# A change to a kernel

A Trainium2 kernel in Tile. Each change is traced through the code before it is run; then its result is given, and at the end why.

## The inputs

From the reference program:

~~~python
D_MODEL = 2048
BATCH = 1
SEQ = 256
DEPTH = 2
DEC_BATCH = 8
DEC_SEQ = 1
PAST_LEN = 1024
PAGE_SIZE = 128
D_MIX = D_MODEL
EPS = 1e-6
ATT_HEAD_DIM = 64
ATT_HEADS = D_MIX // (4 * ATT_HEAD_DIM)
ATT_KV_HEADS = max(1, ATT_HEADS // 4)
ATT_GROUP = ATT_HEADS // ATT_KV_HEADS
D_ATT = ATT_HEADS * ATT_HEAD_DIM
WINDOW = 128
ROPE_THETA = 500000.0
ROPE_DIM = ATT_HEAD_DIM // 4
SSM_HEAD_DIM = 64
SSM_HEADS = D_MIX // (2 * SSM_HEAD_DIM)
D_SSM = SSM_HEADS * SSM_HEAD_DIM
SSM_GROUPS = 2
D_STATE = 128
CONV_WIDTH = 4
CONV_DIM = D_SSM + 2 * SSM_GROUPS * D_STATE
SSM_CHUNK = 128
MLSTM_HEADS = 4
MLSTM_HEAD_DIM = D_MIX // (4 * MLSTM_HEADS)
D_MLSTM = MLSTM_HEADS * MLSTM_HEAD_DIM
MLSTM_CHUNK = 128
D_FF = 4 * D_MODEL
IN_WIDTH = D_ATT + 2 * ATT_KV_HEADS * ATT_HEAD_DIM + D_SSM + CONV_DIM + SSM_HEADS + 4 * D_MLSTM + 2 * MLSTM_HEADS
kernel_name = 'hybrid_swa_ssd_mlstm_step'
~~~

The reference program's inputs, by name, type and shape:

~~~text
x_prompt: float32 [1, 256, 2048]
x_sample: float32 [8, 1, 2048]
cache_swa_k: float32 [2, 8, 128, 2, 64]
cache_swa_v: float32 [2, 8, 128, 2, 64]
state_conv: float32 [2, 8, 3, 1536]
state_ssm: float32 [2, 8, 16, 64, 128]
state_mlstm_C: float32 [2, 8, 4, 128, 128]
state_mlstm_n: float32 [2, 8, 4, 128]
state_mlstm_m: float32 [2, 8, 4]
w_norm_mix: float32 [2, 2048]
w_in: float32 [2, 2048, 5400]
attn_sinks: float32 [2, 2, 4]
conv_w: float32 [2, 4, 1536]
conv_b: float32 [2, 1536]
dt_bias: float32 [2, 16]
a_log: float32 [2, 16]
d_skip: float32 [2, 16]
w_norm_ssm: float32 [2, 1024]
igate_b: float32 [2, 4]
fgate_b: float32 [2, 4]
w_norm_mlstm: float32 [2, 512]
w_out: float32 [2, 2048, 2048]
w_norm_mlp: float32 [2, 2048]
w_up: float32 [2, 2048, 8192]
w_down: float32 [2, 8192, 2048]
w_norm_final: float32 [2048]
~~~

## The kernel

This version passes the check below. Parts that the changes do not touch are left out, as marked.

~~~python
from contextlib import ExitStack
import numpy as np
import concourse.bass as bass
from concourse import mybir
from concourse._compat import with_exitstack
F32 = mybir.dt.float32
F32R = mybir.dt.float32r
BF16 = mybir.dt.bfloat16
I32 = mybir.dt.int32
AF = mybir.ActivationFunctionType
ALU = mybir.AluOpType
AX = mybir.AxisListType
PSUM = bass.MemoryType.PSUM
L = 2
P = 128
T = 264
NS = 8
# ... lines 18 to 23 left out
C_ID, C_COS, C_SIN, C_SEL, C_MLO, C_MUP, C_SS, C_SV, C_SK, C_N = 0, 128, 392, 656, 720, 848, 976, 984, 992, 1000
BUDGET = 1.7
class Half:
    def __init__(self, src, rhs, first, last, done, need=()):
        self.src, self.rhs, self.first, self.last, self.done, self.need = src, rhs, first, last, done, need
@with_exitstack
def trunk(ctx, tc, I, O):
    nc = tc.nc
    vec, act, pool, pe = nc.vector, nc.scalar, nc.gpsimd, nc.tensor
    tt, stt, ts = vec.tensor_tensor, vec.scalar_tensor_tensor, vec.tensor_scalar
    ptt = pool.tensor_tensor
    A = act.activation
    MUL, ADD, SUB, MAX, MIN = ALU.mult, ALU.add, ALU.subtract, ALU.max, ALU.min
    cp = ctx.enter_context(tc.tile_pool(name="cp", bufs=1))
# ... lines 38 to 40 left out
    def st(shape, tag, dt=F32, bufs=1):
        return sp.tile(list(shape), dt, name=tag, tag=tag, bufs=bufs)
    def acc_tile():
        return ps.tile([P, T], F32, name="acc", tag="acc", bufs=2)
    def sg_tile(shape):
        return ps.tile(shape, F32, name="sg", tag="sg", bufs=2)
    def ms_tile(shape):
        return ps.tile(shape, F32, name="ms", tag="ms", bufs=4)
    def ra_tile(shape=(P, T)):
        return st(shape, "ra", bufs=3)
    def ac_tile(shape=(P, T)):
        return st(shape, "ac", bufs=3)
    def eA(shape):
        return st(shape, "eA", bufs=2)
    def eB(shape):
        return st(shape, "eB", bufs=2)
# ... lines 57 to 60 left out
    active = []
    evacs = []
    later_ = []
    def setf(name):
        flags[name] = slot[0]
    def ok(name, lag=1):
        return name in flags and slot[0] >= flags[name] + lag
    def wait(*names, lag=1):
        while not all(ok(n, lag) for n in names):
            yield 0.0
# ... lines 71 to 77 left out
    def run_tasks():
        spent = 0.0
        for g in list(active):
            try:
                spent += next(g)
            except StopIteration:
                active.remove(g)
            if spent > BUDGET:
                break
    def run_evacs():
        while evacs:
            fn, need = evacs[0]
            if not all(ok(n) for n in need):
                return
            evacs.pop(0)
# ... lines 93 to 96 left out
        run_later()
        run_tasks()
    xt = cp.tile([P, KB, T], F32, name="xt")
    cst = cp.tile([P, C_SEL], F32, name="cst")
# ... lines 101 to 107 stand in the diff
    ones = cp.tile([P, P], F32, name="ones")
    zeros = cp.tile([64, P], F32, name="zeros")
    sgn = cp.tile([P, 1], F32, name="sgn")
    pool.memset(ones, 1.0)
    warm = st((P, 1), "coef")
    A(out=warm, in_=ones[:, 0:1], func=AF.Exp)
    pool.memset(zeros, 0.0)
    pool.memset(sgn, 1.0)
    pool.memset(sgn[32:64], -1.0)
    identb = cp.tile([P, P], BF16, name="identb")
    maskb = cp.tile([P, 2, P], BF16, name="maskb")
    sel = cp.tile([P, 64], F32R, name="sel")
# ... lines 120 to 122 left out
    ssq = cp.tile([P, T], F32, name="ssq")
    rb = cp.tile([P, T], F32, name="rb")
    UU = [(uh[:, k], ul[:, k]) for k in range(KB)]
    def split(hi, lo, src):
        act.copy(out=hi, in_=src)
# ... lines 128 to 137 stand in the diff
    def square(total, src, first, eng=None):
        f = eng or ptt
        if first:
            f(out=total, in0=src, in1=src, op=MUL)
        else:
            sq = st((P, T), "sqt")
# ... lines 144 to 165 stand in the diff
        RB = "rb" + n_ + "a"
        R, S, M_ = slice(0, 64), slice(0, 32), slice(32, 64)
        lo, hi = slice(0, 64), slice(64, 128)
        t_ = {}
        def setup():
            hv = t_["hv"] = st((P, 60), "hv")
            pool.tensor_scalar(out=hv, in0=V[:, V_CW:V_CW + 60], scalar1=0.5, scalar2=None, op0=MUL)
            coef = t_["coef"] = st((P, 1), "coef")
            A(out=coef, in_=V[:, V_AL:V_AL + 1], func=AF.Exp)
# ... lines 175 to 186 stand in the diff
        def gates(acc):
            G = t_["G"] = st((P, 12, T), "m3")
            graw = G[:, 0]
            tt(out=graw, in0=acc, in1=rb, op=MUL)
            active.insert(0, gates_rows(G))
        def gates_rows(G):
# ... lines 193 to 196 left out
            ts(out=v2, in0=graw[R], scalar1=gb[R], scalar2=sgn[R], op0=ADD, op1=MUL)
            stt(out=nab, in0=v2, scalar=-1.0, in1=v2, op0=MUL, op1=MIN)
            A(out=ex, in_=nab, func=AF.Exp)
            yield 0.6
            ts(out=dn, in0=ex, scalar1=2.0, scalar2=None, op0=ADD)
# ... lines 202 to 206 left out
            ts(out=pl, in0=z2, scalar1=1.0 / 17, scalar2=None, op0=MUL)
            for d in (15, 13):
                stt(out=pl, in0=pl, scalar=1.0 / d, in1=z2, op0=ADD, op1=MUL)
            yield 1.7
            for d in (11, 9, 7, 5, 3):
                stt(out=pl, in0=pl, scalar=1.0 / d, in1=z2, op0=ADD, op1=MUL)
            yield 1.7
            stt(out=lg, in0=pl, scalar=1.0, in1=z, op0=ADD, op1=MUL)
            ts(out=rl, in0=v2, scalar1=0.0, scalar2=None, op0=MAX)
            stt(out=spl, in0=lg, scalar=2.0, in1=rl, op0=MUL, op1=ADD)
            ts(out=dA, in0=spl, scalar1=coef[R], scalar2=None, op0=MUL)
            yield 1.1
            for c in range(2):
# ... lines 220 to 225 stand in the diff
            tt(out=e, in0=itg, in1=abM, op=SUB)
            yield 1.5
            sm = st((P, 8), "sm")
# ... lines 229 to 237 left out
            A(out=emt[M_], in_=mt, func=AF.Exp, scale=-1.0)
            yield 1.5
            Ra = t_["Ra"] = st((P, 256), "Ra", F32R)
            vec.tensor_copy(out=Ra[S], in_=abS[:, 0:256])
            ts(out=Ra[M_], in0=M[:, 0:256], scalar1=-1.0, scalar2=None, op0=MUL)
            tt(out=Ra[64:96], in0=abS[:, 0:256], in1=Ra[S].bitcast(F32), op=SUB)
            stt(out=Ra[96:128], in0=M[:, 0:256], scalar=-1.0, in1=Ra[M_].bitcast(F32), op0=MUL, op1=SUB)
            Rf = G[R, 1, 0:152]
            ea = G[S, 9]
            A(out=ea, in_=abS, func=AF.Exp)
            A(out=Rf[M_, 24:152], in_=M[:, P:256], func=AF.Exp, scale=-1.0, bias=mprev)
# ... lines 249 to 264 left out
            for c in range(2):
                cs = slice(c * P, c * P + P)
                A(out=wk[:, cs], in_=abS[:, cs], func=AF.Exp, scale=-1.0, bias=abS[:, c * P + 127:c * P + 128])
                ts(out=sm[M_, 1 + c:2 + c], in0=M[:, c * P + 127:c * P + 128], scalar1=-1.0, scalar2=None, op0=MUL)
                A(out=Q[M_, 1, cs], in_=e[:, cs], func=AF.Exp, bias=sm[M_, 1 + c:2 + c])
            yield 1.5
            Rb = t_["Rb"] = st((P, 152), "Rb", F32R)
            vec.tensor_copy(out=Rb[R], in_=Rf)
            tt(out=Rb[64:128], in0=Rf, in1=Rb[R].bitcast(F32), op=SUB)
# ... lines 274 to 277 left out
            pool.tensor_scalar(out=eal[S], in0=ident[S, 0:16], scalar1=ea[:, 255:256], scalar2=None, op0=MUL)
            yield 0.9
            yield 0.0
            qps = ms_tile([P, 4, P])
            for i in range(2):
                for c in range(2):
                    pe.transpose(qps[:, i * 2 + c], Q[:, i, c * P:c * P + P], ident)
            qc = t_["qc"] = st((P, 2, P), "qc")
            q2c = t_["q2c"] = st((P, 2, P), "q2c")
            act.copy(out=qc, in_=qps[:, 0:2])
            act.copy(out=q2c, in_=qps[:, 2:4])
            EX = t_["EX"] = st((P, 8, 16), "EX")
# ... lines 290 to 296 stand in the diff
            pe.matmul(xp, lhsT=ones, rhs=eal, start=True, stop=True)
            dec = t_["dec"] = st((P, 16), "dec")
            act.copy(out=dec, in_=xp)
            for h0 in (0, 2):
                xp = ms_tile([P, 2, 152])
                for h in range(2):
                    pe.matmul(xp[:, h], lhsT=sel[:, 32 + h0 + h:33 + h0 + h].to_broadcast([P, P]), rhs=Rb, start=True, stop=True)
                act.copy(out=EG[:, h0:h0 + 2], in_=xp)
            setf("cols" + n_)
            yield 0.3
        swap = [8, 9, 10, 11, 12, 13, 14, 15, 0, 1, 2, 3, 4, 5, 6, 7] + list(range(16, 32))
        def rope(acc, dsts, fl):
            x = ra_tile()
            tt(out=x, in0=acc, in1=rb, op=MUL)
            w = ac_tile()
# ... lines 312 to 328 left out
        def att_v(acc):
# ... lines 330 to 333 left out
            def rest():
# ... lines 335 to 342 left out
                yield from wait("k" + n_)
# ... lines 344 to 361 left out
        def att_prompt():
            yield from wait(*[f"q{j}" + n_ for j in range(4)], "kv" + n_)
            qT, km, vt = t_["qT"], t_["km"], t_["vt"]
            skb = V[:, V_SKB:V_SKB + 8]
            for c in range(2):
                cs = slice(c * P, c * P + P)
# ... lines 368 to 417 left out
                ot = ms_tile([P, 4, P])
# ... lines 419 to 423 left out
        def att_sample():
            yield from wait(*[f"q{j}" + n_ for j in range(4)], "kv" + n_)
            qT, KT, VC, vnew = t_["qT"], t_["KT"], t_["VC"], t_["vnew"]
# ... lines 427 to 450 left out
            dg = st((P, 64), "adg")
# ... lines 452 to 497 left out
        def bcs(i):
            if "bc" not in t_:
                t_["bc"] = st((P, 4, 288), "bc")
            return t_["bc"][:, i]
# ... lines 502 to 505 left out
        def ssd():
            yield from wait("cols" + n_, *[f"cv{8 + i}" + n_ for i in range(4)])
            bc, qc, q2c, Ra, EX = t_["bc"], t_["qc"], t_["q2c"], t_["Ra"], t_["EX"]
            SA, SB, SC, SD = [st((P, 2112), t) for t in ("hA", "lA", "hB", "lB")]
            xdt = [SA[:, 0:1024], SA[:, 1024:2048]]
            btok = SB[:, 0:512].rearrange("p (a n) -> p a n", a=4)
            cbT = SB[:, 512:1024].rearrange("p (a n) -> p a n", a=4)
            xw0, ytok1 = SC[:, 0:1024], SC[:, 1024:2048]
            xw1, S0T = SD[:, 0:1024], SD[:, 1024:2048]
            ytok = [SB[:, 1024:2048], ytok1]
            bp = ms_tile([P, 4, P])
            for c in range(2):
                for g in range(2):
                    pe.transpose(bp[:, 2 * c + g], bc[:, g, c * P:c * P + P], ident)
            act.copy(out=btok, in_=bp)
            cb = ms_tile([P, 4, P])
            for c in range(2):
# ... lines 523 to 529 stand in the diff
            srow = t_["srow"] = st((P, 4, P), "srow", F32R)
            sr = ms_tile([P, 4, P])
            for i in range(4):
                pe.transpose(sr[:, i], bc[:, i, 160:288], ident)
            act.copy(out=srow, in_=sr)
            tt(out=srow[0:32], in0=sr[96:128], in1=srow[96:128].bitcast(F32), op=SUB)
            cbp = ms_tile([P, 2, NS])
            pe.matmul(cbp, lhsT=ones, rhs=cbs, start=True, stop=True)
            cbb = t_["cbb"] = st((P, 2, NS), "cbb")
            act.copy(out=cbb, in_=cbp)
            yield 0.6
            def x_tokens(jq, c):
                xs = t_["xs"]
                xp = ms_tile([P, 4, P])
                for j in range(4):
                    pe.transpose(xp[:, j], xs[:, 4 * jq + j, c * P:c * P + P], ident)
                xq = xp.rearrange("p j (s d) -> p (j s) d", d=64)
                fs = slice(512 * jq, 512 * jq + 512)
                def col(t, k):
                    return t[:, c, k + 8 * jq:k + 8 * jq + 8].unsqueeze(2).to_broadcast([P, 8, 64])
                def v3(t):
                    return t[:, fs].rearrange("p (h d) -> p h d", d=64)
                tt(out=v3(xdt[c]), in0=xq, in1=col(qc, 64), op=MUL)
                tt(out=v3((xw0, xw1)[c]), in0=xq, in1=col(qc, 96), op=MUL)
            def state(g):
                fs = slice(512 * g, 512 * g + 512)
                s0 = ms_tile([P, 512])
                pe.matmul(s0, lhsT=btok[:, g], rhs=xw0[:, fs], start=True, stop=True)
                act.copy(out=S0T[:, fs], in_=s0)
            def final_state(g):
                fs = slice(512 * g, 512 * g + 512)
                s1 = ms_tile([P, 512])
                pe.matmul(s1, lhsT=btok[:, 2 + g], rhs=xw1[:, fs], start=True, stop=True)
                so = eA([P, 512])
                ptt(out=so.rearrange("p (h d) -> p h d", d=64), in0=S0T[:, fs].rearrange("p (h d) -> p h d", d=64),
                    in1=t_["dec"][:, 8 * g:8 * g + 8].unsqueeze(2).to_broadcast([P, 8, 64]), op=MUL)
# ... lines 566 to 605 stand in the diff
                cs = slice(c * P, c * P + P)
                xs = t_["xs"]
                yp = ms_tile([P, 4, P])
                for j in range(4):
                    hb = 4 * g + j
                    pe.transpose(yp[:, j], ytok[c][:, hb * P:hb * P + P], ident)
                for j in range(4):
                    hb = 4 * g + j
                    stt(out=xs[:, hb, cs], in0=xs[:, hb, cs], scalar=D[:, hb:hb + 1], in1=yp[:, j], op0=MUL, op1=ADD)
                setf(f"y{c}{g}" + n_)
            for jq in range(2):
                yield from wait(*[f"cv{4 * jq + i}" + n_ for i in range(4)])
# ... lines 618 to 624 left out
            active.append(ssm_sample())
# ... lines 626 to 628 left out
            yield 0.0
            final_state(0)
            yield 0.0
# ... lines 632 to 648 stand in the diff
                to_channels(*back.pop(0))
                yield 1.1
            setf("y" + n_)
        def ssm_sample():
            CS = st((P, 8, NS), "CS")
            EX, dtx, srow, xs = t_["EX"], t_["dtx"], t_["srow"], t_["xs"]
            yield from wait("attp" + n_, "atts" + n_)
            S0 = {}
            def load(b):
                S0[b] = st((P, 8, P), "S0", bufs=2)
                nc.sync.dma_start(out=S0[b], in_=I["ssm"][l, b])
            load(0)
            yield 0.0
            load(1)
# ... lines 663 to 665 left out
            for b in range(NS):
                s0 = S0.pop(b)
                bp = sg_tile([P, 4, P])
                pe.matmul(bp, lhsT=ssel[:, b:b + 1].to_broadcast([P, P]), rhs=srow, start=True, stop=True)
# ... lines 670 to 686 left out
            yield from wait("y" + n_)
# ... lines 688 to 691 left out
            tt(out=ys.rearrange("p (g j) b -> p g j b", g=2), in0=dtx.rearrange("p (g j) b -> p g j b", g=2),
               in1=t_["cbb"].unsqueeze(2).to_broadcast([P, 2, 4, NS]), op=MUL)
            tt(out=ys, in0=ys, in1=t1, op=ADD)
            tt(out=t1, in0=xs[:, :, 259:288:4], in1=D.unsqueeze(2).to_broadcast([P, 8, NS]), op=MUL)
            tt(out=xs[:, :, 256:T], in0=ys, in1=t1, op=ADD)
            setf("ys" + n_)
            yield 0.6
        def m_evac(i):
            def f(acc):
# ... lines 701 to 703 left out
                if i < 4:
                    stt(out=dst, in0=acc, scalar=KSC, in1=rb, op0=MUL, op1=MUL)
                else:
                    tt(out=dst, in0=acc, in1=rb, op=MUL)
# ... lines 708 to 713 stand in the diff
            m3, q2c, qc, EG, Ra = t_["m3"], t_["q2c"], t_["qc"], t_["EG"], t_["Ra"]
            mk, mv, mq = m3[:, 0:4], m3[:, 4:8], m3[:, 8:12]
            MC = st((P, 2112), "hB")
            MD = st((P, 2112), "lB")
# ... lines 718 to 722 left out
            for c in range(2):
                cs = slice(c * P, c * P + P)
                kp = ms_tile([P, 4, P])
                for h in range(4):
                    pe.transpose(kp[:, h], mk[:, h, cs], ident)
                tt(out=kw[:, c], in0=kp, in1=q2c[:, c, 32:36].unsqueeze(2).to_broadcast([P, 4, P]), op=MUL)
                vp = ms_tile([P, 4, P])
                for h in range(4):
                    pe.transpose(vp[:, h], mv[:, h, cs], ident)
                act.copy(out=vt1[:, c, :, 0:P], in_=vp)
                yield 0.6
            kws, qgs, n0s, dsum, qk = [t_.setdefault(k, st((P, 4, NS), k)) for k in ("kws", "qgs", "n0s", "dsum", "qk")]
            nc.sync.dma_start(out=n0s, in_=I["mn"][l])
# ... lines 736 to 775 left out
            prev = None
            for c in (0, 1, 2):
                cs = slice(c * P, c * P + P)
# ... lines 779 to 797 left out
                if c < 2:
                    sg = sg_tile([P, 4, P])
# ... lines 800 to 802 left out
                    E = eA([P, 4, P])
                    for h in range(4):
                        A(out=E[:, h], in_=sg[:, h], func=AF.Exp, bias=qc[:, c, 32 + h:33 + h])
                    qkp = sg_tile([P, 4, P])
                    for h in range(4):
                        pe.matmul(qkp[:, h], lhsT=mk[:, h, cs], rhs=mq[:, h, cs], start=True, stop=True)
                    sw = eB([P, 4, P])
                    tt(out=sw, in0=qkp, in1=E, op=MUL)
# ... lines 811 to 814 left out
                if prev is not None:
                    pcs = slice(pc * P, pc * P + P)
                    stt(out=den, in0=den, scalar=-1.0, in1=den, op0=MUL, op1=MAX)
                    tt(out=den, in0=den, in1=q2c[:, pc, 64 + 32 - 32:68], op=MAX)
                    vec.reciprocal(out=r_, in_=den)
                    stt(out=v_, in0=n2, scalar=1.0 / 128, in1=r_, op0=MUL, op1=MUL)
                    tt(out=v_, in0=v_, in1=r_, op=MUL)
                    ts(out=v_, in0=v_, scalar1=EPS, scalar2=None, op0=ADD)
                    rsqrt(y_, v_, x_)
                    stt(out=x_, in0=y_, scalar=0.5, in1=r_, op0=MUL, op1=MUL)
                    hn = junk
# ... lines 826 to 831 stand in the diff
                    for h in range(4):
                        A(out=num[:, h, pcs], in_=hp[:, h], func=AF.Copy, scale=V[:, V_NML + h:V_NML + h + 1])
                    yield 0.0
                prev = nprev
            setf("mp" + n_)
        def mlstm_sample():
# ... lines 838 to 842 left out
            def load(b2):
                mCs[b2] = st((P, 2, 4, P), "S0", bufs=2)
                nc.sync.dma_start(out=mCs[b2], in_=I["mC"][l, :, 2 * b2:2 * b2 + 2])
            load(0)
            load(1)
            yield 0.0
            sums = ms_tile([P, 2, 4, NS])
            pe.matmul(sums[:, 0], lhsT=ones, rhs=qk, start=True, stop=True)
            pe.matmul(sums[:, 1], lhsT=ones, rhs=dsum, start=True, stop=True)
# ... lines 852 to 854 left out
            for b2 in range(4):
                mC = mCs.pop(b2)
                pr = tb((P, 2, 4, P))
                for i in range(2):
                    b = 2 * b2 + i
                    qb = ms_tile([P, 4, P])
                    pe.matmul(qb, lhsT=ssel[:, 8 + b:9 + b].to_broadcast([P, P]), rhs=row, start=True, stop=True)
                    tt(out=pr[:, i], in0=qb, in1=mC[:, i], op=MUL)
                    ptt(out=mC[:, i], in0=mC[:, i], in1=EG[:, :, b].unsqueeze(2).to_broadcast([P, 4, P]), op=MUL)
# ... lines 864 to 866 left out
                for h in range(4):
                    A(out=pr[:, 1, h], in_=pr[:, 1, h], func=AF.Copy, accum_out=cqs[:, h, 2 * b2 + 1:2 * b2 + 2])
                for i in range(2):
                    b = 2 * b2 + i
                    kb = ms_tile([P, 4, P])
                    pe.matmul(kb, lhsT=ssel[:, 16 + b:17 + b].to_broadcast([P, P]), rhs=row, start=True, stop=True)
                    tt(out=kv[:, i], in0=kb, in1=vws[:, :, b].unsqueeze(2).to_broadcast([P, 4, P]), op=MUL)
                ptt(out=mC, in0=mC, in1=kv, op=ADD)
                nc.sync.dma_start(out=O["C_s"][l, :, 2 * b2:2 * b2 + 2], in_=mC)
                if b2 + 2 < 4:
                    load(b2 + 2)
                yield 1.9
            tt(out=cqs, in0=cqs, in1=EG[:, :, 0:8], op=MUL)
            ns, sq = st((P, 4, NS), "ns"), st((P, 4, NS), "nsq")
# ... lines 881 to 887 stand in the diff
            stt(out=d_, in0=sb[:, 1], scalar=-1.0, in1=sb[:, 1], op0=MUL, op1=MAX)
            tt(out=d_, in0=d_, in1=EG[:, :, 16:24], op=MAX)
            vec.reciprocal(out=r_, in_=d_)
            stt(out=v_, in0=n2, scalar=1.0 / 128, in1=r_, op0=MUL, op1=MUL)
            tt(out=v_, in0=v_, in1=r_, op=MUL)
            ts(out=v_, in0=v_, scalar1=EPS, scalar2=None, op0=ADD)
            rsqrt(y_, v_, d_)
            stt(out=y_, in0=y_, scalar=0.5, in1=r_, op0=MUL, op1=MUL)
            tt(out=ns, in0=ns, in1=y_, op=MUL)
            tt(out=t_["num"][:, :, 256:T], in0=ns, in1=V[:, V_NML:V_NML + 4].unsqueeze(2).to_broadcast([P, 4, NS]), op=MUL)
            setf("mso" + n_)
            yield 1.3
        def z_evac(j):
            g = j // 4
            def f(acc):
                zt = ra_tile()
                tt(out=zt, in0=acc, in1=rb, op=MUL)
                th = ac_tile()
                A(out=th, in_=zt, func=AF.Tanh, scale=0.5)
                def rest():
                    yield 0.0
                    yield from wait("ys" + n_)
                    if j % 4 == 0:
                        t_["ysq"] = st((P, T), "ysq")
                    y = t_["xs"][:, j, 0:T]
                    stt(out=zt, in0=th, scalar=1.0, in1=zt, op0=ADD, op1=MUL)
# ... lines 914 to 957 stand in the diff
        cbs_ += [conv(8 + i, lambda i=i: bcs(i)) for i in range(4)]
        cbs_ += [conv(i, lambda i=i: xss(i)) for i in range(8)]
        cbs_ += [m_evac(i) for i in range(12)] + [z_evac(j) for j in range(8)] + [o_evac(h) for h in range(4)]
        items = []
        for g, f in enumerate(cbs_):
# ... lines 963 to 970 stand in the diff
                if hf == 1:
# ... lines 972 to 978 stand in the diff
    def group_items(src, rhs, done, need_evac):
        f = (lambda k: rhs[k]) if isinstance(rhs, list) else rhs
        return [Half(src[:, 0:8], f, True, False, None), Half(src[:, 8:16], lambda k: f(8 + k), False, True, (done, need_evac))]
    def x_done(g, wcol, rbname):
        make_u(g, wcol)
        square(ssq, xt[:, g], g == 0)
        if g == KB - 1:
            active.insert(0, norm_rb(rbname))
    def norm_rb(name):
        yield 0.0
        yield from spread_rsqrt(ssq, 1.0 / 2048, EPS, rb, name)
    def mlp(l):
        t_ = {}
        RB = f"rb{l}b"
        def hid(k):
            if "h" not in t_:
                t_["h"] = [st((P, 8, T), t, F32R) for t in ("hA", "lA", "hB", "lB")]
            h = t_["h"]
            return h[2 * (k // 8)][:, k % 8], h[2 * (k // 8) + 1][:, k % 8]
        def up_evac(g):
            def f(acc):
# ... lines 1000 to 1022 left out
    def last_block(g):
        if not yw:
            a, b = st((P, 12, T), "m3"), st((P, 4, T), "bc")
            yw.extend([a[:, k] for k in range(12)] + [b[:, k] for k in range(4)])
        A(out=yw[g], in_=xt[:, g], func=AF.Copy, scale=wfin[:, g:g + 1])
        square(ssq, xt[:, g], g == 0, tt if g == KB - 1 else ptt)
# ... lines 1029 to 1033 left out
    def load(i):
        if i < len(items):
            raws[i] = wp.tile([P, 8, P], F32, name="raw", bufs=3)
            nc.sync.dma_start(out=raws[i], in_=items[i].src)
    def cut(i):
        if i < len(items):
            raw = raws.pop(i)
            h = wp.tile([P, 8, P], F32R, name="hi", bufs=3)
            o = wp.tile([P, 8, P], F32R, name="lo", bufs=3)
            split(h, o, raw)
# ... lines 1044 to 1076 stand in the diff
    pool.tensor_copy(out=maskb.rearrange("p a b -> p (a b)"), in_=cst2[:, C_MLO - C_SEL:C_MLO - C_SEL + 2 * P])
    pool.tensor_copy(out=identb, in_=ident)
    acc = None
    for i, it in enumerate(items):
        slot[0] += 1
        if getattr(it, "pre", None):
            it.pre()
        run_evacs()
        load(i + 4)
# ... lines 1086 to 1095 stand in the diff
            pe.matmul(acc, lhsT=h[:, k], rhs=rh, start=it.first and k == 0, stop=False)
            pe.matmul(acc, lhsT=h[:, k], rhs=rl, start=False, stop=False)
        for k in range(8):
            pe.matmul(acc, lhsT=o[:, k], rhs=it.rhs(k)[0], start=False, stop=it.last and k == 7)
        if it.last:
            fn, need = it.done
            evacs.append((lambda fn=fn, a=acc: fn(a), need))
    while evacs or active or later_:
        tick()
    for _ in spread_rsqrt(ssq, 1.0 / 2048, EPS, rb, "end"):
# ... lines 1106 to 1112 left out
def _constants():
    c = np.zeros((P, C_N), np.float32)
    c[:, C_ID:C_ID + P] = np.eye(P)
    for h in range(64):
        c[h, C_SEL + h] = c[h + 64, C_SEL + h] = 1.0
    pp, ff = np.arange(P)[:, None], np.arange(P)[None, :]
    c[:, C_MLO:C_MLO + P] = np.where(pp > ff, -1e30, 0.0)
    c[:, C_MUP:C_MUP + P] = np.where(ff > pp, -1e30, 0.0)
    inv = np.power(np.float32(500000.0), -np.arange(8, dtype=np.float32) / np.float32(8)).astype(np.float32)
    pos = np.concatenate([np.arange(256), np.full(NS, 1024)]).astype(np.float32)
    ang = (inv[:, None] * pos[None, :]).astype(np.float32).astype(np.float64)
    c[:, C_COS:C_COS + T] = 1.0
    for base in (0, 64):
        c[base:base + 8, C_COS:C_COS + T] = c[base + 8:base + 16, C_COS:C_COS + T] = np.cos(ang)
        c[base:base + 8, C_SIN:C_SIN + T] = -np.sin(ang)
        c[base + 8:base + 16, C_SIN:C_SIN + T] = np.sin(ang)
    for b in range(NS):
# ... lines 1130 to 1141 stand in the diff
    f = np.float32
    x = np.concatenate([x_prompt[0], x_sample[:, 0]], 0).T.reshape(KB, P, T).transpose(1, 0, 2)
    heads = [h for j in range(4) for h in (j, 4 + j)]
    s = dict(q=0, k=512, v=640, z=768, xbc=1792, dt=3328, mq=3344, mk=3856, mv=4368, mo=4880, mi=5392, mf=5396)
    wg = np.zeros((L, 2048, P), f)
# ... lines 1147 to 1149 left out
    wq = np.concatenate([w_in[:, :, 64 * h:64 * h + 64] for h in heads], 2)
    win = np.concatenate([
        wg, w_in[:, :, s['k']:s['k'] + 128], w_in[:, :, s['v']:s['v'] + 128], wq,
        w_in[:, :, s['xbc'] + 1024:s['xbc'] + 1536], w_in[:, :, s['xbc']:s['xbc'] + 1024],
# ... lines 1154 to 1161 stand in the diff
    v = np.zeros((L, P, V_N), f)
    v[:, :, V_NMIX:V_NMIX + 16] = w_norm_mix.reshape(L, KB, P).transpose(0, 2, 1)
    v[:, :, V_NMLP:V_NMLP + 16] = w_norm_mlp.reshape(L, KB, P).transpose(0, 2, 1)
# ... lines 1165 to 1177 left out
    v[:, :, V_SKC] = np.tile(sk, (1, 16))
    v[:, 32:36, V_M0:V_M0 + 8] = state_mlstm_m.transpose(0, 2, 1)
    kt = np.zeros((L, P, NS, 129), f)
    kt[:, :, :, :128] = cache_swa_k.reshape(L, NS, 128, P).transpose(0, 3, 1, 2)
    vc = cache_swa_v.reshape(L, NS, 128, P).transpose(0, 2, 1, 3)
# ... lines 1183 to 1192 stand in the diff
def _returned(r):
    y = r["y"].transpose(2, 1, 0).reshape(T, 2048)
    mt = r["mt"]
    k_s = r["k_s"][:, :, :, 1:].transpose(0, 2, 3, 1).reshape(L, NS, 128, 2, 64)
    v_s = np.concatenate([r["v_s"][:, 1:].transpose(0, 2, 1, 3), r["v_new"].transpose(0, 2, 1)[:, :, None]], 2)
    cs = r["conv_s"].reshape(L, P, 12, NS, 4)[..., 1:].transpose(0, 3, 4, 2, 1).reshape(L, NS, 3, 1536)
    out = (
# ... lines 1200 to 1205 left out
        k_s, v_s.reshape(L, NS, 128, 2, 64), cs,
        r["ssm_s"].reshape(L, NS, 2, 64, 8, P).transpose(0, 1, 4, 2, 3, 5).reshape(L, NS, 16, 64, P),
        r["C_s"].transpose(0, 2, 3, 4, 1), r["n_s"].transpose(0, 3, 2, 1), mt[:, :, 1:].transpose(0, 2, 1))
    return tuple(np.ascontiguousarray(a) for a in out)
def kernel(**inputs):
    import concourse.bacc as bacc
    import concourse.tile as tile
    from concourse.bass_utils import run_bass_kernel_spmd
# ... lines 1214 to 1225 left out
~~~

## The check

Each version is built for the chip and then run in the instruction-level simulator with its race detector on. The run must end, and the outputs must be finite and agree with the reference within bounds. A version can fail by a data race, a semaphore race, a deadlock, NaN or inf, wrong values, a read of memory that it has not written, or a refusal by the build. The simulator fills memory that was never written with NaN and refuses most reads of bytes that still belong to an earlier tile. Tile gives a tile its slot at its first write; tiles of one tag take their slots in the order in which the code first writes them, while other ready work may be reordered; a deadlock over slots is found when the kernel is built.

## Change 1, to the kernel above

~~~diff
--- before.py
+++ after.py
@@ -101,7 +101,6 @@
     cst2 = tb([P, C_N - C_SEL])
     vecs = [cp.tile([P, V_N], F32, name=f"vec{l}") for l in range(L)]
     wfin = cp.tile([P, KB], F32, name="wfin")
-    nc.scalar.dma_start(out=vecs[0], in_=I["vecs"][0])
     ident = cst[:, C_ID:C_ID + P]
     cosT = cst[:, C_COS:C_COS + T]
     sinT = cst[:, C_SIN:C_SIN + T]
@@ -128,10 +127,13 @@
         tt(out=lo, in0=src, in1=hi.bitcast(F32), op=SUB)
     def rsqrt(y, v, t):
         ts(out=y.bitcast(I32), in0=v.bitcast(I32), scalar1=-0.5, scalar2=1597463007.0, op0=MUL, op1=ADD)
-        for _ in range(3):
-            stt(out=t, in0=y, scalar=-0.5, in1=y, op0=MUL, op1=MUL)
-            tt(out=t, in0=t, in1=v, op=MUL)
-            stt(out=y, in0=t, scalar=1.5, in1=y, op0=ADD, op1=MUL)
+        stt(out=t, in0=y, scalar=0.375 ** 0.5, in1=y, op0=MUL, op1=MUL)
+        tt(out=t, in0=t, in1=v, op=MUL)
+        stt(out=t, in0=t, scalar=-1.25 / 0.375 ** 0.5, in1=t, op0=ADD, op1=MUL)
+        stt(out=y, in0=t, scalar=1.875, in1=y, op0=ADD, op1=MUL)
+        stt(out=t, in0=y, scalar=-0.5, in1=y, op0=MUL, op1=MUL)
+        tt(out=t, in0=t, in1=v, op=MUL)
+        stt(out=y, in0=t, scalar=1.5, in1=y, op0=ADD, op1=MUL)
     def make_u(j, wcol):
         A(out=uh[:, j], in_=xt[:, j], func=AF.Copy, scale=wcol)
         stt(out=ul[:, j], in0=xt[:, j], scalar=wcol, in1=uh[:, j].bitcast(F32), op0=MUL, op1=SUB)
@@ -144,22 +146,14 @@
             f(out=sq, in0=src, in1=src, op=MUL)
             f(out=total, in0=total, in1=sq, op=ADD)
     def spread_rsqrt(total, scale, eps, out, name):
-        cps = ms_tile([P, 3])
-        for c, t0 in enumerate((0, P, T - P)):
-            pe.matmul(cps[:, c:c + 1], lhsT=total[:, t0:t0 + P], rhs=ones[:, 0:1], start=True, stop=True)
-        w = st((P, 9), "nrm", bufs=2)
-        ts(out=w[:, 0:3], in0=cps, scalar1=scale, scalar2=eps, op0=MUL, op1=ADD)
-        rsqrt(w[:, 3:6], w[:, 0:3], w[:, 6:9])
-        dg = st((P, T), "sqt")
-        for c in range(2):
-            ts(out=dg[:, c * P:c * P + P], in0=ident, scalar1=w[:, 3 + c:4 + c], scalar2=None, op0=MUL)
-        ts(out=dg[:, 256:T], in0=ident[:, 120:P], scalar1=w[:, 5:6], scalar2=None, op0=MUL)
-        yield 1.2
         s = ms_tile([P, T])
-        pe.matmul(s, lhsT=ones, rhs=dg, start=True, stop=True)
-        act.copy(out=out, in_=s)
+        pe.matmul(s, lhsT=ones, rhs=total, start=True, stop=True)
+        v, t = total, ac_tile()
+        ts(out=v, in0=s, scalar1=scale, scalar2=eps, op0=MUL, op1=ADD)
+        yield 0.3
+        rsqrt(out, v, t)
         setf(name)
-        yield 0.0
+        yield 3.5
     def mixers(l):
         V = vecs[l]
         n_ = f"{l}"
@@ -175,12 +169,10 @@
             pool.tensor_scalar(out=coef, in0=coef, scalar1=-1.0, scalar2=None, op0=MUL)
             t_["scv"] = st((P, 12, 32), "scv")
             t_["pco"] = st((P, 12, 3), "pco")
-            t_["psel"] = st((P, 8, P), "bc", F32R)
             t_["KT"] = st((P, NS, 129), "S0", bufs=2)
             t_["VC"] = st((P, NS, P), "S0", bufs=2)
             nc.sync.dma_start(out=t_["KT"], in_=I["kt"][l])
             nc.sync.dma_start(out=t_["VC"], in_=I["vc"][l])
-            nc.gpsimd.dma_start(out=t_["psel"], in_=I["psel"].bitcast(F32R))
             nc.sync.dma_start(out=t_["scv"], in_=I["scv"][l])
             if l + 1 < L:
                 nc.sync.dma_start(out=vecs[l + 1], in_=I["vecs"][l + 1])
@@ -220,6 +212,9 @@
                 cs = slice(c * P, c * P + P)
                 vec.tensor_tensor_scan(out=ab[:, cs], data0=dA[:, cs], data1=zeros, initial=0.0, op0=ADD, op1=ADD)
             vec.tensor_copy(out=ab[:, 256:T], in_=dA[:, 256:T])
+            psel = st((P, 8, P), "bc", F32R)
+            pool.tensor_copy(out=psel.rearrange("p j (s i) -> p (j s) i", s=2),
+                             in_=sel[:, 0:16].bitcast(F32).unsqueeze(2).to_broadcast([P, 16, 64]))
             itg, e, M, mt = [G[M_, i] for i in range(8, 12)]
             abS, abM = G[S, 7], G[M_, 7]
             ts(out=itg, in0=graw[64:96], scalar1=gb[64:96], scalar2=None, op0=ADD)
@@ -290,7 +285,7 @@
             EG = t_["EG"] = st((P, 4, 152), "EG")
             xp = ms_tile([P, 8, 16])
             for j in range(8):
-                pe.matmul(xp[:, j], lhsT=t_["psel"][:, j], rhs=Rb[:, 0:16], start=True, stop=True)
+                pe.matmul(xp[:, j], lhsT=psel[:, j], rhs=Rb[:, 0:16], start=True, stop=True)
             act.copy(out=EX, in_=xp)
             yield 0.3
             xp = ms_tile([P, 16])
@@ -523,7 +518,7 @@
                 cs = slice(c * P, c * P + P)
                 for g in range(2):
                     pe.matmul(cb[:, 2 * c + g], lhsT=bc[:, g, cs], rhs=bc[:, 2 + g, cs], start=True, stop=True)
-            act.copy(out=cbT, in_=cb)
+            stt(out=cbT, in0=maskb[:, 0].unsqueeze(1).to_broadcast([P, 4, P]), scalar=0.0, in1=cb, op0=ALU.is_ge, op1=MUL)
             cbs = st((P, 2, NS), "cbs")
             tt(out=cbs, in0=bc[:, 0:2, 259:288:4], in1=bc[:, 2:4, 259:288:4], op=MUL)
             yield 0.1
@@ -566,40 +561,39 @@
                 tt(out=so, in0=s1, in1=so, op=ADD)
                 later(lambda: nc.sync.dma_start(out=O["ssm_p"][l, :, fs], in_=so))
             ybank = {}
-            def seg(c, q):
-                cs = slice(c * P, c * P + P)
-                sg = sg_tile([P, 4, P])
-                pe.matmul(sg, lhsT=identb, rhs=maskb[:, 0].unsqueeze(1).to_broadcast([P, 4, P]), start=True, stop=False)
-                for i in range(4):
-                    h = 4 * q + i
-                    pe.matmul(sg[:, i], lhsT=sel[:, h:h + 1].to_broadcast([P, P]), rhs=Ra[:, cs], start=False, stop=i == 3)
-                E = eA([P, 4, P])
-                for i in range(4):
-                    A(out=E[:, i], in_=sg[:, i], func=AF.Exp, bias=qc[:, c, 4 * q + i:4 * q + i + 1])
-                wT = eB([P, 4, P])
-                tt(out=wT, in0=E, in1=cbT[:, 2 * c + q // 2].unsqueeze(1).to_broadcast([P, 4, P]), op=MUL)
-                return c, q, wT
-            def intra(c, q, wT):
-                cs = slice(c * P, c * P + P)
-                g = q // 2
+            def seg(p):
+                sg = sg_tile([P, 2, 2, P])
+                for i in range(2):
+                    pe.matmul(sg[:, i].rearrange("p c t -> p (c t)"), lhsT=sel[:, 2 * p + i:2 * p + i + 1].to_broadcast([P, P]),
+                              rhs=Ra, start=True, stop=True)
+                E = eA([P, 2, 2, P])
+                for i in range(2):
+                    for c in range(2):
+                        A(out=E[:, i, c], in_=sg[:, i, c], func=AF.Exp, bias=qc[:, c, 2 * p + i:2 * p + i + 1])
+                wT = eB([P, 2, 2, P])
+                cbg = cbT.rearrange("p (c g) n -> p g c n", c=2)[:, p // 4]
+                for i in range(2):
+                    stt(out=wT[:, i], in0=E[:, i], scalar=1.0, in1=cbg, op0=MIN, op1=MUL)
+                return p, wT
+            def intra(p, wT):
+                g = p // 4
                 fs = slice(512 * g, 512 * g + 512)
-                if q % 2 == 0:
-                    ybank[c, g] = ms_tile([P, 512])
-                    if c == 1:
-                        yi = ms_tile([P, 512])
-                        pe.matmul(yi, lhsT=bc[:, 2 + g, cs], rhs=S0T[:, fs], start=True, stop=True)
-                        tt(out=ytok[1][:, fs].rearrange("p (h d) -> p h d", d=64), in0=yi.rearrange("p (h d) -> p h d", d=64),
-                           in1=q2c[:, 1, 96 + 8 * g:104 + 8 * g].unsqueeze(2).to_broadcast([P, 8, 64]), op=MUL)
-                yb = ybank[c, g]
-                for i in range(4):
-                    h = 4 * q + i
-                    pe.matmul(yb[:, 64 * (h % 8):64 * (h % 8) + 64], lhsT=wT[:, i], rhs=xdt[c][:, 64 * h:64 * h + 64], start=True, stop=True)
-                if q % 2 == 1:
-                    if c == 0:
-                        act.copy(out=ytok[0][:, fs], in_=yb)
-                    else:
-                        tt(out=ytok[1][:, fs], in0=yb, in1=ytok[1][:, fs], op=ADD)
-                    back.append((c, g))
+                if p % 4 == 0:
+                    yi = ms_tile([P, 512])
+                    pe.matmul(yi, lhsT=bc[:, 2 + g, P:256], rhs=S0T[:, fs], start=True, stop=True)
+                    tt(out=ytok[1][:, fs].rearrange("p (h d) -> p h d", d=64), in0=yi.rearrange("p (h d) -> p h d", d=64),
+                       in1=q2c[:, 1, 96 + 8 * g:104 + 8 * g].unsqueeze(2).to_broadcast([P, 8, 64]), op=MUL)
+                    for c in range(2):
+                        ybank[c, g] = ms_tile([P, 512])
+                for i in range(2):
+                    h = 2 * p + i
+                    for c in range(2):
+                        pe.matmul(ybank[c, g][:, 64 * (h % 8):64 * (h % 8) + 64], lhsT=wT[:, i, c], rhs=xdt[c][:, 64 * h:64 * h + 64],
+                                  start=True, stop=True)
+                if p % 4 == 3:
+                    act.copy(out=ytok[0][:, fs], in_=ybank[0, g])
+                    tt(out=ytok[1][:, fs], in0=ybank[1, g], in1=ytok[1][:, fs], op=ADD)
+                    back.extend([(0, g), (1, g)])
             back = []
             D = V[:, V_D:V_D + 8]
             def to_channels(c, g):
@@ -632,17 +626,16 @@
             final_state(1)
             yield 0.0
             prev = None
-            for c in range(2):
-                for q in range(4):
-                    ready = list(back)
-                    if prev is not None:
-                        intra(*prev)
-                    prev = seg(c, q)
-                    yield 0.9
-                    for x in ready:
-                        to_channels(*x)
-                        back.remove(x)
-                        yield 1.1
+            for p in range(8):
+                ready = list(back)
+                if prev is not None:
+                    intra(*prev)
+                prev = seg(p)
+                yield 0.9
+                for x in ready:
+                    to_channels(*x)
+                    back.remove(x)
+                    yield 1.1
             intra(*prev)
             yield 0.7
             while back:
@@ -708,6 +701,8 @@
                 setf(f"m{i}" + n_)
                 if i == 11:
                     active.append(mlstm())
+                    active.append(att_mix())
+                    active.append(x_mix())
             return f
         def mlstm():
             yield from wait("m11" + n_, "y" + n_, "ys" + n_)
@@ -826,6 +821,7 @@
                     for hh in range(4):
                         A(out=hn[:, hh], in_=nps[hh // 2][:, hh % 2, 0:P], func=AF.Copy, scale=x_[:, hh:hh + 1])
                     yield 1.2
+                    yield 0.0
                     hp = ms_tile([P, 4, P])
                     for h in range(4):
                         pe.transpose(hp[:, h], hn[:, h], ident)
@@ -881,7 +877,8 @@
             tt(out=ns, in0=mv[:, :, 256:T], in1=sb[:, 0], op=MUL)
             tt(out=ns, in0=ns, in1=cqs, op=ADD)
             tt(out=sq, in0=ns, in1=ns, op=MUL)
-            yield 0.3
+            yield 0.9
+            yield 0.0
             n2 = ms_tile([P, 4, NS])
             pe.matmul(n2, lhsT=ones, rhs=sq, start=True, stop=True)
             d_, r_, v_, y_ = [st((P, 4, NS), f"ms{i}") for i in range(4)]
@@ -914,44 +911,47 @@
                     tt(out=y, in0=y, in1=zt, op=MUL)
                     square(t_["ysq"], y, j % 4 == 0)
                     if j % 4 == 3:
-                        active.append(y_norm(g, t_["ysq"]))
+                        active.insert(0, y_norm(g, t_["ysq"]))
                     yield 0.7
                 active.insert(0, rest())
             return f
         def y_norm(g, ysq):
-            yield 0.0
-            if g == 0:
-                t_["YH"], t_["YL"] = st((P, 8, T), "hA", F32R), st((P, 8, T), "lA", F32R)
+            yield from wait(("xa", "xb")[g] + n_)
             rs = st((P, T), "Bb")
             yield from spread_rsqrt(ysq, 1.0 / 512, 4 * EPS, rs, f"rs{g}" + n_)
             for j in range(4 * g, 4 * g + 4):
                 y = t_["xs"][:, j, 0:T]
                 stt(out=y, in0=y, scalar=V[:, V_NSSM + j:V_NSSM + j + 1], in1=rs, op0=MUL, op1=MUL)
-                split(t_["YH"][:, j], t_["YL"][:, j], y)
+                split(t_["mh"][g][:, j % 4], t_["ml"][g][:, j % 4], y)
                 yield 0.75
             setf(f"mix{g}" + n_)
+        def mix_tiles(g):
+            a, b = (("hA", "lA"), ("hB", "lB"))[g]
+            t_.setdefault("mh", {})[g], t_.setdefault("ml", {})[g] = st((P, 8, T), a, F32R), st((P, 8, T), b, F32R)
+        def att_mix():
+            yield from wait("y" + n_, "attp" + n_, "atts" + n_)
+            mix_tiles(0)
+            for j in range(4):
+                split(t_["mh"][0][:, 4 + j], t_["ml"][0][:, 4 + j], t_["qT"][:, j])
+                yield 0.4
+            setf("xa" + n_)
         def x_mix():
             yield from wait("mp" + n_)
-            XH, XL = t_["XH"], t_["XL"] = st((P, 8, T), "hB", F32R), st((P, 8, T), "lB", F32R)
-            qT = t_["qT"]
-            for j in range(4):
-                split(XH[:, j], XL[:, j], qT[:, j])
-                yield 0.4
-            setf("xa" + n_)
+            mix_tiles(1)
+            setf("xb" + n_)
         def o_evac(h):
             def f(acc):
                 if h == 0:
-                    active.append(x_mix())
                     t_["ot"] = tb((P, 4, T))
                 ot = t_["ot"][:, h]
                 tt(out=ot, in0=acc, in1=rb, op=MUL)
                 A(out=ot, in_=ot, func=AF.Tanh, scale=0.5)
                 def rest():
-                    yield from wait("xa" + n_, "mso" + n_)
+                    yield from wait("xb" + n_, "mso" + n_)
                     stt(out=ot, in0=ot, scalar=1.0, in1=t_["num"][:, h], op0=ADD, op1=MUL)
-                    split(t_["XH"][:, 4 + h], t_["XL"][:, 4 + h], ot)
+                    split(t_["mh"][1][:, 4 + h], t_["ml"][1][:, 4 + h], ot)
                     setf(f"h{h}" + n_)
-                    yield 0.7
+                    yield 1.3
                 active.append(rest())
             return f
         cbs_ = [gates, att_k, att_v] + [att_q(j) for j in range(4)]
@@ -963,8 +963,7 @@
             items += group_items(I["w_in"][l, g], UU, f, [RB])
         items[0].pre = setup
         def mix_rhs(hf):
-            a, b = (("YH", "YL"), ("XH", "XL"))[hf]
-            return lambda k: (t_[a][:, k], t_[b][:, k])
+            return lambda k: (t_["mh"][hf][:, k], t_["ml"][hf][:, k])
         def out_evac(hf, g):
             def f(acc):
                 tt(out=xt[:, g], in0=acc, in1=xt[:, g], op=ADD)
@@ -972,7 +971,7 @@
                     x_done(g, V[:, V_NMLP + g:V_NMLP + g + 1], "rb" + n_ + "b")
             return f
         for hf in range(2):
-            need = (["mix0" + n_, "mix1" + n_], [f"h{h}" + n_ for h in range(4)])[hf]
+            need = (["mix0" + n_], ["mix1" + n_] + [f"h{h}" + n_ for h in range(4)])[hf]
             for g in range(KB):
                 items.append(Half(I["w_out"][l, hf, g], mix_rhs(hf), True, True, (out_evac(hf, g), []), need))
         return items
@@ -1044,33 +1043,36 @@
             splits[i] = (h, o)
     def load_x(eng, a, b):
         eng.dma_start(out=xt[:, a:b], in_=I["x"][:, a:b])
+    load(0)
+    nc.sync.dma_start(out=vecs[0], in_=I["vecs"][0])
     load_x(nc.sync, 0, 2)
-    load_x(nc.scalar, 2, 4)
-    load(0)
+    load_x(nc.sync, 2, 4)
     load_x(nc.sync, 4, 8)
-    load_x(nc.scalar, 8, 12)
+    load_x(nc.sync, 8, 12)
     load(1)
     load_x(nc.sync, 12, 16)
     load(2)
-    nc.scalar.dma_start(out=cst2, in_=I["cst"][:, C_SEL:C_N])
-    nc.scalar.dma_start(out=cst, in_=I["cst"][:, 0:C_SEL])
-    nc.scalar.dma_start(out=wfin, in_=I["wfin"])
+    nc.sync.dma_start(out=cst2, in_=I["cst"][:, C_SEL:C_N])
+    nc.sync.dma_start(out=cst, in_=I["cst"][:, 0:C_SEL])
+    nc.sync.dma_start(out=wfin, in_=I["wfin"])
     xsq = [st((P, 8, T), t) for t in ("hA", "lA")]
+    cut(0)
     for j in range(KB):
         make_u(j, vecs[0][:, V_NMIX + j:V_NMIX + j + 1])
         if j % 4 == 3:
             k = (j - 3) % 8
             ptt(out=xsq[j // 8][:, k:k + 4], in0=xt[:, j - 3:j + 1], in1=xt[:, j - 3:j + 1], op=MUL)
-        if j == 3:
-            cut(0)
-        if j == 11:
+        if j == 13:
             cut(1)
-    for x in xsq:
-        tt(out=x[:, 0:4], in0=x[:, 0:4], in1=x[:, 4:8], op=ADD)
-    tt(out=xsq[0][:, 0:4], in0=xsq[0][:, 0:4], in1=xsq[1][:, 0:4], op=ADD)
-    tt(out=xsq[0][:, 0:2], in0=xsq[0][:, 0:2], in1=xsq[0][:, 2:4], op=ADD)
-    tt(out=ssq, in0=xsq[0][:, 0], in1=xsq[0][:, 1], op=ADD)
-    active.append(norm_rb("rb0a"))
+    def first_sums():
+        for x in xsq:
+            tt(out=x[:, 0:4], in0=x[:, 0:4], in1=x[:, 4:8], op=ADD)
+        yield 2.4
+        tt(out=xsq[0][:, 0:4], in0=xsq[0][:, 0:4], in1=xsq[1][:, 0:4], op=ADD)
+        tt(out=xsq[0][:, 0:2], in0=xsq[0][:, 0:2], in1=xsq[0][:, 2:4], op=ADD)
+        tt(out=ssq, in0=xsq[0][:, 0], in1=xsq[0][:, 1], op=ADD)
+        yield from norm_rb("rb0a")
+    active.append(first_sums())
     load(3)
     pool.tensor_copy(out=sel, in_=cst2[:, 0:64])
     pool.tensor_copy(out=ssel, in_=cst2[:, C_SS - C_SEL:C_SS - C_SEL + 24])
@@ -1086,10 +1088,10 @@
         cut(i + 2)
         run_later()
         run_tasks()
-        while not all(ok(n) for n in it.need) or (it.first and len(evacs) > 1):
+        while not all(ok(n) for n in it.need) or (it.first and len(evacs) > (3 if i < 10 else 1)):
             tick()
         if it.first:
-            acc = acc_tile()
+            acc = ms_tile([P, T]) if 4 <= i < 8 else acc_tile()
         h, o = splits.pop(i)
         for k in range(8):
             rh, rl = it.rhs(k)
@@ -1130,12 +1132,7 @@
         c[99 + 4 * b, C_SS + b] = c[3 + 4 * b, C_SS + b] = 1.0
         c[56 + b, C_SK + b] = c[88 + b, C_SK + b] = 1.0
         c[120 + b, C_SV + b] = c[24 + b, C_SV + b] = 1.0
-    psel = np.zeros((P, 8, P), np.float32)
-    for j in range(8):
-        for s in range(2):
-            for off in (0, 64):
-                psel[off + 2 * j + s, j, 64 * s:64 * s + 64] = 1.0
-    return c, psel
+    return c
 def _layouts(x_prompt, x_sample, cache_swa_k, cache_swa_v, state_conv, state_ssm, state_mlstm_C, state_mlstm_n,
              state_mlstm_m, w_norm_mix, w_in, attn_sinks, conv_w, conv_b, dt_bias, a_log, d_skip, w_norm_ssm,
              igate_b, fgate_b, w_norm_mlstm, w_out, w_norm_mlp, w_up, w_down, w_norm_final):
@@ -1154,8 +1151,8 @@
         w_in[:, :, s['mk']:s['mk'] + 512], w_in[:, :, s['mv']:s['mv'] + 512], w_in[:, :, s['mq']:s['mq'] + 512],
         w_in[:, :, s['z']:s['z'] + 1024], w_in[:, :, s['mo']:s['mo'] + 512]], 2)
     win = win.reshape(L, KB, P, G_IN, P).transpose(0, 3, 2, 1, 4)
-    wo_x = np.concatenate([w_out[:, 64 * h:64 * h + 64] for h in heads] + [w_out[:, 1536:2048]], 1)
-    wo = np.stack([w_out[:, 512:1536], wo_x], 1)
+    wo = np.stack([
+        np.concatenate([w_out[:, 512:1024]] + [w_out[:, 64 * h:64 * h + 64] for h in heads], 1), w_out[:, 1024:2048]], 1)
     wo = wo.reshape(L, 2, 8, P, KB, P).transpose(0, 1, 4, 3, 2, 5)
     wu = w_up.reshape(L, KB, P, 64, P).transpose(0, 3, 2, 1, 4)
     wd = w_down.reshape(L, 4, KB, P, KB, P).transpose(0, 1, 4, 3, 2, 5)
@@ -1183,10 +1180,10 @@
     scv = np.zeros((L, P, 12, NS, 4), f)
     scv[..., :3] = state_conv.reshape(L, NS, 3, 12, P).transpose(0, 4, 3, 1, 2)
     ssm = state_ssm.reshape(L, NS, 8, 2, 64, P).transpose(0, 1, 3, 4, 2, 5).reshape(L, NS, P, 8, P)
-    c, psel = _constants()
+    c = _constants()
     return dict(x=x, w_in=win, w_out=wo, w_up=wu, w_down=wd, vecs=v, wfin=w_norm_final.reshape(KB, P).T, kt=kt, vc=vc,
                 scv=scv.reshape(L, P, 12, 32), ssm=ssm, mC=state_mlstm_C.transpose(0, 4, 1, 2, 3),
-                mn=state_mlstm_n.transpose(0, 3, 2, 1), cst=c, psel=psel)
+                mn=state_mlstm_n.transpose(0, 3, 2, 1), cst=c)
 OUTS = dict(y=(P, KB, T), mt=(L, 4, 9), ssm_p=(L, P, 1024), ssm_s=(L, NS, P, 8, P), conv_p=(L, P, 12, 3),
             conv_s=(L, P, 12, 32), C_p=(L, P, 4, P), n_p=(L, P, 4), C_s=(L, P, NS, 4, P), n_s=(L, P, 4, NS),
             k_p=(L, P, P), v_p=(L, P, P), k_s=(L, P, NS, 129), v_s=(L, P, NS, P), v_new=(L, P, NS))
~~~

### Trace

1. Hunks in order.
- `vecs[0]` load moves to the sync queue.
- `rsqrt`: one second-order step and one Newton step replace three Newton steps.
- `spread_rsqrt`: one `ms` tile, `v` aliases `total`, `t` comes from tag `ac`.
- `psel` (tag `bc`, F32R) is now built by a GpSimd copy in `gates_rows`.
- `cbT` is masked by `is_ge` on `maskb[:, 0]`.
- `seg(p)`/`intra(p)`: head pairs, no mask matmul, `MIN` with 1.0, two `ybank` tiles live.
- `att_mix`, `x_mix` start at `i == 11`; `mh`/`ml` on tags `hA`, `lA`, `hB`, `lB`; yields, `need` lists and `wo` change.
- Prologue reordered, `first_sums` is a task; `acc` from `ms` for `4 <= i < 8`; up to 3 pending evacs for `i < 10`.

2. `rsqrt`. With u = y²v and a = √0.375: t = a·u, then (a·u − 1.25/a)·a·u = 0.375u² − 1.25u, then y·(t + 1.875). That is the second-order step. The seed error near 3.5% falls to about 2.5·0.035³ ≈ 1e-4, and Newton gives 1.5·1e-8. Accuracy holds. `y`, `v`, `t` do not overlap at any printed call.

3. `spread_rsqrt`. `ones.T @ total` puts the partition sum on all 128 partitions; 264 fp32 columns is 1056 B, within one bank. `total` is overwritten after the matmul reads it, which Tile orders. Is `ssq` or `ysq` rewritten across `yield 0.3`? `square(ssq, ..., g == 0)` of the next norm follows evacs that need the `RB` flag, and `ysq` is a fresh tile at `j % 4 == 0`. Is the `ac` slot a cycle? `t` is first written and last read inside one `rsqrt` segment. `z_evac`'s `rest()` holds an `ac` tile until `ys`, and `y_norm` starts only after four of those finish. No printed cycle.

4. `psel`. `sel[k, h]` is 1 at k = h and h+64. Row (j s) = 2j+s broadcast over 64 columns gives `psel[off+2j+s, j, 64s:64s+64] = 1`, the removed table. `sel` is written by `pool.tensor_copy(out=sel, in_=cst2[:, 0:64])` with an F32R output from GpSimd in the prologue, so engine and dtype are accepted and the write comes first. Does tag `bc` (one slot) get first written by `bcs` earlier? Groups 0 to 6 are gates, k, v, q0..q3; `bcs` starts at group 7, which finishes at item 15. RB: `first_sums` runs at i=0 (2.4), i=1 (`yield 0.0`), i=2 (0.3), i=3 sets the flag at slot 4; `gates` runs at i=4. `gates_rows` sits near the list head and advances one segment per slot; the printed yields put the `psel` write near i=8 to 9, before group 7's evac at i=16. Its matmul reads come roughly six to eight yields later, near i=15 to 16. Those reads existed at the same place before, with RB set one slot earlier; the new evac limit does not speed groups past i=10. `conv` and parts of lines 193 to 264 are left out, so the margin is not settled here.

5. Mask. `C_MLO` holds −1e30 where partition > column, 0.0 elsewhere. `is_ge 0.0` gives 1 where column ≥ partition, times `cb`. One input is PSUM, which is legal. `cb` index is 2c+g, so `"p (c g) n -> p g c n"` with `[:, p // 4]` gives [P, c, n]. Heads 2p, 2p+1: p=3 gives 6, 7 in group 0; p=4 gives 8, 9 in group 1. Correct.

6. `seg`. `sg` is [P, 2, 2, 128] fp32, 2 KiB, one bank; each matmul writes 256 columns with `start=True, stop=True`, so nothing accumulates. `bias=qc[:, c, h]` matches the old index. What does `E` hold where the partition exceeds the column, now that the −1e30 matmul is gone? `sg[s, t]` is `ab[t]` (hi + lo rows of `Ra`), and the bias is −`ab[s]`, since the valid side must be exp(ab[t] − ab[s]). `ab` is a running sum of `dA = spl·coef` with `coef = −exp(a_log)`, so it decreases. For t < s the exponent is positive, up to the sum of dt·|A| across 127 tokens. fp32 exp overflows above 88.7, which needs a mean dt·|A| above 0.7 per token. With dt = softplus(projection + `dt_bias`), a unit-scale projection and |A| of several units, that is within reach. `setup_inputs` is left out, so the magnitudes cannot be computed.

7. Does the clamp close it? `stt(out=wT[:, i], in0=E[:, i], scalar=1.0, in1=cbg, op0=MIN, op1=MUL)` gives min(inf, 1) = 1, times a masked 0, which is 0. On the valid side E ≤ 1 up to rounding. So `wT` is finite and correct; any inf lives only in `E`. The check demands finite outputs, which this meets, but an inf written to `E` and read by the `stt` is a non-finite value on the way. Whether the simulator stops on it, the Trainium skill does not say.

8. `ms` slots (4). `intra` takes `yi`, released after its `tt`, then two `ybank` tiles held from p=0 to 3. At loop p=4, `intra(3)` evacuates both. At p=5 `intra(4)` takes two more and `to_channels` takes one `yp` at a time: three live. Other tasks have two slots at least, and printed uses are evacuated within their segment. For `acc`: items 0, 2 use `acc`, items 4, 6 use `ms`. At i=2, `s` takes `ms` and is read at once. At i=4 evacs 0 and 1 run if their needs are met; pending evacs never exceed 3 plus the new group, and 2 `acc` + 2 `ms` cover groups 0 to 3. Item 8 reuses group 0's slot, evacuated at i=4.

9. `hA`/`lA`. `att_mix` takes them after `y`, which `ssd` sets after its last use of `xdt` and `ytok`. `xsq` on the same tags is consumed at i=0, 1. `ssm_sample` reads `srow`, `cbb`, `EX`, not `SA`/`SB`, in printed lines. `tb` is left out; `mlstm` shows only `hB`, `lB`.

10. `hB`/`lB`. `x_mix` waits for `mp`, then sets `xb`; first writes come from `y_norm(1)` (columns 0:4) and `o_evac` (4:8), both behind `xb`. `y_norm(1)` blocks only itself; `mp` needs `m11`, `y`, `ys`. Half 0 needs `mix0`, which follows `xa`; half 1 needs `mix1` and `h0..h3`. All eight blocks are written before use.

11. `wo`. Half 0: rows 512:1024 (SSM blocks 0 to 3), then attention heads in `qT` order. Half 1: 1024:1536 (SSM 4 to 7), 1536:2048 (mLSTM). This matches `mh[g][:, j % 4]` and `[:, 4 + j]`.

12. Prologue. `load(0)` precedes `cut(0)`, `load(1)` precedes `cut(1)`; `vecs[0]` is loaded before `make_u`. `raw` has 3 slots: `load(3)` follows `cut(0)`.

13. Weighing. No race, slot cycle or index fault follows from the printed lines. The riskiest new access is the read of the unmasked `E`; `op0=MIN` with 1.0 against the zeroed `cbT` closes it for the outputs. Overflow in `E` depends on unseen inputs, and a stop on it depends on the simulator; it ranks first among possible failures, a slot deadlock on `bc` or `ms` second. The forecast is a pass, with modest confidence.

Verdict before the run: it passes the check (chance of passing: 57 in 100).

### Result

The version produced NaN or inf.

~~~text
NonfiniteError: dt.float32@sg_2444_set+256:[[512, 128], [1, 128]]_acted has 3570 nonfinite elements, 21.78955078125%
~~~

## Trying a fix

Steps 6 and 7 found it: `sg` at `+256` is `sg[:, 1, 0]` in `seg`, and 3570 of its 128 × 128 exponentials (21.79%) overflow. `MIN` acts after `Exp`. The exponent must be masked beforehand; the removed mask matmul does that for all four blocks at once.

~~~diff
--- before.py
+++ after.py
@@ -564,7 +564,9 @@
             def seg(p):
                 sg = sg_tile([P, 2, 2, P])
+                pe.matmul(sg.rearrange("p i c t -> p (i c) t"), lhsT=identb, rhs=maskb[:, 0].unsqueeze(1).to_broadcast([P, 4, P]),
+                          start=True, stop=False)
                 for i in range(2):
                     pe.matmul(sg[:, i].rearrange("p c t -> p (c t)"), lhsT=sel[:, 2 * p + i:2 * p + i + 1].to_broadcast([P, P]),
-                              rhs=Ra, start=True, stop=True)
+                              rhs=Ra, start=False, stop=i == 1)
                 E = eA([P, 2, 2, P])
                 for i in range(2):
~~~

Every block of `sg` now holds −1e30 where the partition exceeds the column, so `Exp` gives 0 there and at most about 1 elsewhere. One start covers the 2 KiB bank and both head matmuls accumulate onto it, as four did before. No tile or slot is added. The build already succeeded, so a slot deadlock is unlikely; wrong values or a race later in the run, hidden by the early stop, are the remaining risk. Chance of passing: 83 in 100.

The patched version passed the check.

The run confirms that the overflow is gone once the mask precedes `Exp`; the patched version was not run on a chip. The patch cures the fault at its source. It takes back the removal of the mask matmul, one per `seg(p)`, and keeps the head pairs. The `is_ge` factor in `cbT` and the `MIN` with 1.0 stay and are now redundant. The try says that the exponent must be masked beforehand, but bounding it is enough: adding the bias to `sg` and taking the minimum with 0 before `Exp` should also avoid the overflow, with the `is_ge` factor then still needed. That was not run.

## Why change 1 failed

The deciding rule is read from the message, since the check itself says only that outputs must be finite and that "NaN or inf" fails: a non-finite result of an activation (`_acted`) fails where it is produced. Before the change the −1e30 mask matmul protected this `Exp`. By the code's arithmetic, min(inf, 1)·0 = 0, so likely only the checker objects; not run on a chip.

The trace in hindsight. Step 6 found the overflow and called it "within reach". Step 7 then let it go: "The check demands finite outputs, which this meets". It left the stop to the simulator's unknown behaviour. The check also lists "NaN or inf" as a failure without limiting it to outputs, and the same step calls the inf in `E` "a non-finite value on the way". Step 13 relied on the same reading with "closes it for the outputs" and forecast a pass while ranking this failure first.

The second suspect, a slot deadlock on `bc` or `ms`, was no fault. The failing version built, and the patched version adds only the mask matmul and changes the start and stop flags of the matmuls after it, with no new tile.

To carry over. When a change moves a causal mask from before an `Exp` to a clamp or zero factor after it, work out the sign and range of the exponent on the masked side. Under a check that fails on inf along the way, a later `MIN` does not close it.
